# A change to a kernel

A Trainium2 kernel in raw Bass. Each change is traced through the code before it is run; then its result is given, and at the end why.

## The inputs

From the reference program:

~~~python
D_MODEL = 2048
BATCH = 1
SEQ = 1024
DEPTH = 1
D_MIX = D_MODEL
HEAD_DIM = 64
RWKV_WIDTH = D_MIX // 2
RWKV_HEADS = RWKV_WIDTH // HEAD_DIM
DECAY_LORA = 64
ICLR_LORA = 64
ATTN_WIDTH = D_MIX - RWKV_WIDTH
ATTN_Q_HEADS = ATTN_WIDTH // HEAD_DIM
GQA_GROUP = 8
ATTN_KV_HEADS = ATTN_Q_HEADS // GQA_GROUP
KV_WIDTH = ATTN_KV_HEADS * HEAD_DIM
WINDOW = 128
BLOCK = 128
RMS_EPS = 1e-5
LNX_EPS = 64e-5
NEG_INF = -1e30
RWKV_COLS = 4 * RWKV_WIDTH + DECAY_LORA + ICLR_LORA
ATTN_COLS = 2 * ATTN_WIDTH + 2 * KV_WIDTH
IN_COLS = RWKV_COLS + ATTN_COLS
kernel_name = "hymba_rwkv7_swa_sink_alibi_block"
_drawn_inputs = setup_inputs
def setup_inputs(seed: int = 0) -> dict:
    key = jax.random.key(seed)
    ks = jax.random.split(key, 20)
    f32 = jnp.float32
    L = DEPTH
    x = jax.random.normal(ks[0], (BATCH, SEQ, D_MODEL), f32)
    norm_gain = 1.0 + 0.05 * jax.random.normal(ks[1], (L, D_MODEL), f32)
    w_in = jax.random.normal(ks[2], (L, D_MODEL, IN_COLS), f32) * D_MODEL ** -0.5
    mu_rwkv = jax.random.uniform(ks[3], (L, RWKV_COLS), f32)
    w0 = jax.random.uniform(ks[4], (L, RWKV_WIDTH), f32, minval=-4.0, maxval=1.0)
    w_up = jax.random.normal(ks[5], (L, DECAY_LORA, RWKV_WIDTH), f32) * 0.5 * DECAY_LORA ** -0.5
    a0 = 0.5 * jax.random.normal(ks[6], (L, RWKV_WIDTH), f32)
    a_up = jax.random.normal(ks[7], (L, ICLR_LORA, RWKV_WIDTH), f32) * 0.5 * ICLR_LORA ** -0.5
    k_k = 0.85 + 0.05 * jax.random.normal(ks[8], (L, RWKV_WIDTH), f32)
    k_a = 1.0 + 0.05 * jax.random.normal(ks[9], (L, RWKV_WIDTH), f32)
    r_k = -0.04 + 0.02 * jax.random.normal(ks[10], (L, RWKV_HEADS, HEAD_DIM), f32)
    lnx_gain = 1.0 + 0.05 * jax.random.normal(ks[11], (L, RWKV_WIDTH), f32)
    lnx_bias = 0.01 * jax.random.normal(ks[12], (L, RWKV_WIDTH), f32)
    attn_sinks = 0.5 * jax.random.normal(ks[13], (L, ATTN_Q_HEADS), f32)
    w_out = jax.random.normal(ks[14], (L, D_MIX, D_MODEL), f32) * D_MIX ** -0.5
    final_gain = 1.0 + 0.05 * jax.random.normal(ks[15], (D_MODEL,), f32)
    return {"x": x, "norm_gain": norm_gain, "w_in": w_in, "mu_rwkv": mu_rwkv, "w0": w0,
            "w_up": w_up, "a0": a0, "a_up": a_up, "k_k": k_k, "k_a": k_a, "r_k": r_k,
            "lnx_gain": lnx_gain, "lnx_bias": lnx_bias, "attn_sinks": attn_sinks,
            "w_out": w_out, "final_gain": final_gain}
def setup_inputs(seed=0):
    import zlib
    import numpy as np
    out = dict(_drawn_inputs(seed))
    spreads = {}
    factors = {'w_up': 4.345,
     'k_k': 32.098,
     'k_a': 3.496,
     'r_k': 4.218,
     'lnx_gain': 3.563,
     'lnx_bias': 26.272,
     'attn_sinks': 6.888}
    for name, (base, spread) in spreads.items():
        noise = np.random.default_rng([zlib.crc32(name.encode()), seed]).standard_normal(out[name].shape)
        drawn = base * np.exp(spread * noise) if base else spread * noise
        out[name] = __import__('jax').numpy.asarray(drawn.astype(out[name].dtype))
    for name, factor in factors.items():
        out[name] = (out[name] * factor).astype(out[name].dtype)
    return out
~~~

## The kernel

This version passes the check below. Parts that the changes do not touch are left out, as marked.

~~~python
import math
from contextlib import ExitStack
import concourse.bass as bass
import numpy as np
from concourse import mybir
F32 = mybir.dt.float32
F32R = mybir.dt.float32r
U8 = mybir.dt.uint8
ALU = mybir.AluOpType
ACT = mybir.ActivationFunctionType
AX = mybir.AxisListType.X
P = 128
T = 1024
D = 2048
KC = D // P
HD = 64
PAIRS = 8
HEADS = 2 * PAIRS
LORA = 64
# ... lines 20 to 24 left out
C = 64
BT = 128
SUB = 32
SETS = 4
OWN = SUB // SETS
HALF = T // 2
SB = BT // 2
KEYS = BT + SB
NB = HALF // BT
NCH = HALF // C
BH = 2 * NB
# ... lines 36 to 42 left out
INTERVALS = 2 * PAIRS
# ... lines 44 to 49 left out
RAW, SPLIT, STAGE, SECOND = 3, 5, 5, 3
# ... lines 51 to 62 left out
def constants():
# ... lines 64 to 66 left out
    t["ident"] = (r == c)
    t["same_head"] = (r // HD == c // HD)
    t["mean"] = np.full((128, 128), 1.0 / D)
    s, u = r % C, np.arange(C)[None, :]
    t["amask"] = np.concatenate([s <= u, s < u, s < u, s <= u], axis=1)
    key = np.arange(KEYS)[None, :]
    d = BT + r % SB - key
    t["dist"] = np.where((d >= 0) & (d < BT), d, 1e33)
    t["dist0"] = np.where((d >= 0) & (d < BT) & (key + r - r % SB >= BT), d, 1e33)
# ... lines 76 to 88 left out
def quarter_at(gq):
    s, part_ = divmod(gq, 4)
    for first in IN_TURN:
        if first <= s < first + 2:
            part_, second = divmod(gq - 4 * first, 2)
            return first + second, part_
# ... lines 95 to 100 stand in the diff
    return slice(0, C) if c == 0 else slice(C, 2 * C)
def head_rows(hh):
    return slice(hh * HD, (hh + 1) * HD)
TURNS = ((0, 0), (1, 1), (0, 1), (1, 0))
def many(ap, n):
    return ap.unsqueeze(1).broadcast_to([ap.shape[0], n, ap.shape[1]])
def program(nc, io, scr):
    with ExitStack() as ctx:
# ... lines 109 to 124 left out
        own_stage = [sb(f"stage{i}", [P, HALF]) for i in range(3)]
# ... lines 126 to 128 left out
        decay = sb("decay", [P, NCH, C + 1])
# ... lines 130 to 143 left out
        qr = sb("qr", [P, NB, 4, C])
        v = sb("v", [P, HALF])
        q = sb("q", [P, HALF])
        sa = sb("sa", [P, HALF])
        gs = sb("gs", [P, HALF])
        bs = sb("bs", [P, HALF])
        kw = sb("kw", [P, 2, BT + T])
        va = sb("va", [P, 1 + T // BT, P])
        vs = sb("vs", [P, NB + 2, HD])
# ... lines 153 to 156 left out
        kkt, kkt_r = with_rounded("kkt", [P, BH, C])
# ... lines 158 to 160 left out
        xt = sb("xt", [P, BH, C])
        ym = sb("ym", [P, BH, C])
        zs, zs_r = with_rounded("zs", [P, BH, C])
        wr, wr_r = with_rounded("wr", [P, BH, C])
        score = sb("score", [P, 4, 2 * BT])
        pt = sb("pt", [P, 2, HALF])
        state = sb("state", [P, PAIRS, HD])
        states = sb("states", [P, NCH + 1, HD])
        sub_ident = sb("sub_ident", [P, SUB * OWN])
        y = ym[:].rearrange("p (b h) d -> p b h d", h=2)
        ysq = zs
        hs = wr[:].rearrange("p (b h) d -> p b h d", h=2)
        score_at = score[:].rearrange("p x t -> p (x t)")[:, 0:4 * KEYS]
# ... lines 174 to 179 stand in the diff
        sq = [a, s1]
        stage = [[own_stage[0][:], own_stage[1][:], own_stage[2][:], k, sw]] * 3
        kw_f = kw[:].rearrange("p v t -> p (v t)")
        stage.append([own_stage[0][:], own_stage[1][:], own_stage[2][:], kw_f[:, 0:HALF], kw_f[:, HALF:2 * HALF]])
        second = [late[:, i] for i in range(SECOND)]
        second_sq = [score[:, 0:2].rearrange("p f t -> p (f t)"), score[:, 2:4].rearrange("p f t -> p (f t)")]
        sq_sum = pt[:, 0]
# ... lines 187 to 189 left out
        flat = [z[:].rearrange("p b t -> p (b t)") for z in (xt, ym, zs, wr, kkt)]
# ... lines 191 to 193 left out
        xn = [[work[:, i] for i in range(8)] + [late[:, i] for i in range(8)],
              flat + [q[:], sa[:], gs[:], bs[:], score_f[:, 0], score_f[:, 1],
                      pt[:, 0], pt[:, 1]]]
        psum = ctx.enter_context(nc.psum_tensor("psum", [P, 8, HALF], F32))
# ... lines 198 to 201 left out
        x_landed = [sem(f"x_landed{i}") for i in range(STAGE)]
# ... lines 203 to 206 left out
        x_high, x_ready, x_squared, sq_used = sem("x_high"), sem("x_ready"), sem("x_squared"), sem("sq_used")
# ... lines 208 to 213 left out
        k_ready, squares, norm_done, inv_ready = sem("k_ready"), sem("squares"), sem("norm_done"), sem("inv_ready")
# ... lines 215 to 220 left out
        t_full, t_read, kkt_full, kkt_read = sem("t_full"), sem("t_read"), sem("kkt_full"), sem("kkt_read")
# ... lines 222 to 224 left out
        s_full, s_read, negmax = sem("s_full"), sem("s_read"), sem("negmax")
        p_ready, p_norm = sem("p_ready"), sem("p_norm")
        pt_full, pt_read = sem("pt_full"), sem("pt_read")
        o_full, mixa_ready, mixa_stored = sem("o_full"), sem("mixa_ready"), sem("mixa_stored")
# ... lines 229 to 246 left out
        def const(name):
            return cst[:, slice(*CONSTS[name])]
# ... lines 249 to 251 left out
        def current(gq):
            return [(j, gq - base(j)) for j in range(INTERVALS + 1) if 0 <= gq - base(j) < TAIL]
        def chunk_group(gq):
            for ph in range(1, 4):
                group, odd = divmod(gq - (4 * FIRST[ph] - 6), 2)
                if 0 <= group < 4 and not odd:
                    return ph, group
            return None
        with nc.Block() as block:
            @block.sync
            def _(sp):
# ... lines 263 to 268 left out
                def load_x(ph, c):
                    x = 16 * ph + c
                    if x >= STAGE:
                        sp.wait_ge(x_ready, x - STAGE + 1)
                    if ph == 0 and c >= STAGE:
# ... lines 274 to 279 stand in the diff
                    if ph < 2:
                        src = io["x_t"][c, :, cols]
                    else:
                        if c < PAIRS:
                            sp.wait_ge(mix_stored, 16 * (PAIRS * (ph - 2) + c + 1))
                        else:
                            sp.wait_ge(mixa_stored, 16 * (PAIRS * (ph - 2) + c - PAIRS + 1))
                        src = scr["MIX"][c, :, cols]
                    sp.dma_start(stage[ph][x % STAGE], src).then_inc(x_landed[x % STAGE], 16)
# ... lines 289 to 296 left out
                def recurrence(i, at):
                    if at == 2:
                        sp.wait_ge(a_read, 2 * i + 2)
                        blocks = scr["L"].rearrange("(x c m s t) -> x c s m t", x=2, c=2, s=SUB, t=SUB)
                        for x in range(2):
                            for c in range(2):
                                first = us_rows(c).start + SUB * x
                                sp.dma_start(blocks[x, c],
                                             am[first:first + SUB, :, :, c, 1 - c, SUB * x:SUB * (x + 1)].rearrange(
# ... lines 306 to 312 left out
                    if at == 12:
                        sp.wait_ge(inv_done, i + 1)
                        sp.dma_start(scr["X"].rearrange("(p f) -> p f", p=HD), sub_io[0:HD, 0]).then_inc(x_out, 16)
                        sp.wait_ge(sub_done, i + 1)
                        rows = scr["XT"].rearrange("(p j q s) -> q p j s", j=OWN, q=SETS, s=SUB)
                        for q_ in range(SETS):
                            sp.dma_start(rows[q_], sub_xt[q_::SETS]).then_inc(xt_out, 16)
                        sp.wait_ge(x_out, 16 * (i + 1))
                        columns = scr["X"].rearrange("(c m s j) -> c s m j", c=2, s=SUB, j=OWN)
                        for c in range(2):
                            first = us_rows(c).start
                            sp.dma_start(sub_io[first:first + SUB, 0].rearrange("s (m j) -> s m j", j=OWN), columns[c]
                                         ).then_inc(x_back, 16)
                    if at == 13:
                        sp.wait_ge(xt_out, SETS * 16 * (i + 1))
                        sp.wait_ge(u_full, 2 * i)
                        rows = scr["XT"].rearrange("(x m h t s) -> x h t m s", x=2, h=2, t=SUB, s=SUB)
                        for hh in range(2):
                            for x in range(2):
                                first = HD * hh + SUB * x
                                sp.dma_start(xt[first:first + SUB, :, SUB * x:SUB * (x + 1)], rows[x, hh]
                                             ).then_inc(xt_back, 16)
# ... lines 335 to 341 stand in the diff
                        sp.dma_start(scr["MIX"][n, :, cols], ym[:].rearrange("p m t -> p (m t)")
                                     ).then_inc(mix_stored, 16)
                def residual(u):
                    if u >= 2:
                        sp.wait_ge(tile_read, OUT0 + u - 1)
                    else:
                        sp.wait_ge(rkr_ready, INTERVALS)
                        sp.wait_ge(lora_done, 2 * INTERVALS)
                        sp.wait_ge(exps, INTERVALS)
                    h, t = divmod(u, KC)
# ... lines 352 to 403 left out
            def _(pool):
                count = [0]
                def then(ins):
                    ins.then_inc(pool_steps, 1)
                    count[0] += 1
                    pool.wait_ge(pool_steps, count[0])
                def inverses(i):
# ... lines 411 to 417 left out
                    for s in range(SUB - 1):
# ... lines 419 to 423 left out
                        rows = sub_x[:, s + 1:, 0:width]
# ... lines 425 to 433 left out
                def accumulate(u):
                    pool.wait_ge(c_squared, u + 1)
                    if u % KC == 0:
                        pool.wait_ge(t_full, 3 * INTERVALS)
                        pool.wait_ge(bonus_read, INTERVALS)
# ... lines 439 to 461 left out
            def _(act):
                def copy(dst, src, scale=1.0):
                    return nc.scalar.activation(dst, src, ACT.Copy, scale=scale)
                def high(gq):
# ... lines 466 to 468 left out
                    copy(w_hi[gq % SPLIT][:], w_raw[gq % RAW][:]).then_inc(w_high, 1)
                def slices(ph, group):
                    if ph:
                        act.wait_ge(w_used, 4 * (FIRST[ph] - 2) + 2 * group + 2)
                    for c in range(4 * group, 4 * group + 4):
                        x = 16 * ph + c
                        act.wait_ge(x_landed[x % STAGE], 16 * (x // STAGE + 1))
                        scale = par1[:, c:c + 1] if ph < 2 else 1.0
                        copy(x_hi[:, c], stage[ph][x % STAGE], scale).then_inc(x_high, 1)
                        if ph == 0:
                            if c >= 2:
                                act.wait_ge(sq_used, c - 1)
                            nc.scalar.activation(sq[c % 2], stage[0][x % STAGE], ACT.Square).then_inc(x_squared, 1)
# ... lines 482 to 504 left out
                def channels(j, at):
# ... lines 506 to 514 left out
                    if at == 3:
                        act.wait_ge(summed, j + 1)
                        nc.scalar.activation(decay[:, :, 1:C + 1], sw.rearrange("p (c t) -> p c t", t=C),
# ... lines 518 to 525 left out
                    if at == (20 if last_of_half(j) else 22):
                        act.wait_ge(rkr_ready, j + 1)
                        copy(zs_r[:], s1).then_inc(rkr_high, 1)
# ... lines 529 to 534 left out
                def exponentials(i, rnd):
                    act.wait_ge(negmax, 2 * i + rnd + 1)
                    for x in range(4):
                        nc.scalar.activation(prob[:, x], prob[:, x], ACT.Exp, bias=top[:, 1, x:x + 1],
                                             accum_out=top[:, 2, x:x + 1])
# ... lines 540 to 548 stand in the diff
                        for m in range(2):
                            act.wait_ge(t_full, 3 * i + m + 1)
                            copy(late[:, 4 + m], psum[:, 6 + m]).then_inc(t_read, 1)
                        act.wait_ge(t_full, 3 * i + 3)
                        for c in range(2):
                            ins = copy(late[vs_rows(c), 6 + c], psum[vs_rows(c), 2])
                        ins.then_inc(t_read, 1)
                    if at == 6:
                        for c in range(2):
                            act.wait_ge(z_full, i + 1)
                            ins = copy(zs[:, NB * c:NB * (c + 1)].rearrange("p b d -> p (b d)"),
                                       psum[:, 2 + c, 0:NB * C], -1.0)
                        ins.then_inc(z_read, 1)
                    if at == 7:
# ... lines 563 to 576 stand in the diff
                    if at == 25:
                        act.wait_ge(y_centred, i + 1)
                        if i < INTERVALS - 1:
                            act.wait_ge(bonus_done, i + 2)
                        nc.scalar.activation(ysq[:], ym[:], ACT.Square).then_inc(y_squared, 1)
                    if at == 27:
                        act.wait_ge(y_var, i + 1)
                        nc.scalar.activation(stat[:, 1], stat[:, 1], ACT.Sqrt, bias=eps[:, 1:2], scale=1.0 / HD
                                             ).then_inc(y_root, 1)
                def values_by_chunk(i):
                    act.wait_ge(u_full, 2 * i + 1)
                    for c, hh in TURNS:
                        us = us_rows(c)
                        ins = copy(uv[us, c, :, hh], psum[us, 4 + hh, 0:NB * C].rearrange("p (b d) -> p b d", b=NB))
                    ins.then_inc(u_read, 1)
                def chain(i, m):
                    act.wait_ge(state_full, NCH * i + m + 1)
                    dst = states[:, m + 1] if m < NCH - 1 else state[:, i % PAIRS]
                    copy(dst, psum[:, 6, m * HD:(m + 1) * HD], pc[:, i % 2, m:m + 1]).then_inc(state_new, 1)
                def square(u):
                    h, t = divmod(u, KC)
# ... lines 598 to 643 left out
            def _(dve):
                count = [0]
                def then(ins):
                    ins.then_inc(steps, 1)
                    count[0] += 1
                    dve.wait_ge(steps, count[0])
                def low(gq):
# ... lines 651 to 653 left out
                def slices(ph, group):
                    for c in range(4 * group, 4 * group + 4):
# ... lines 656 to 658 left out
                        if ph < 2:
                            ins = nc.vector.scalar_tensor_tensor(x_lo[:, c], src, par1[:, c:c + 1], hi,
                                                                 ALU.mult, ALU.subtract)
                        else:
                            ins = nc.vector.tensor_tensor(x_lo[:, c], src, hi, ALU.subtract)
                        ins.then_inc(x_ready, 1)
# ... lines 665 to 684 left out
                def prepare(gq):
# ... lines 686 to 706 left out
                    if at == 8:
# ... lines 708 to 710 left out
                        cols = slice(BT + h * HALF, BT + (h + 1) * HALF)
# ... lines 712 to 720 left out
                def channels(j, at):
# ... lines 722 to 732 left out
                    if at == 7:
                        dve.wait_ge(exps, j + 1)
                        nc.vector.tensor_copy(pc[:, j % 2], decay[:, :, C])
                        dve.wait_ge(sigma_a, j + 1)
                        dve.wait_ge(t_full, 3 * j)
                        then(nc.vector.scalar_tensor_tensor(sw, k, p(n, "k_k"), a, ALU.mult, ALU.mult))
                        then(nc.vector.tensor_tensor(
                            kb[:, :, 1:3].rearrange("p b s t -> p b (s t)"), sw.rearrange("p (b t) -> p b t", b=NB),
                            grow.rearrange("p (b t) -> p b t", b=NB), ALU.mult))
                    if at == 8:
                        then(nc.vector.tensor_scalar(a, a, 1.0, p(n, "k_a"), ALU.subtract, ALU.mult))
                        then(nc.vector.scalar_tensor_tensor(a, a, 1.0, k, ALU.add, ALU.mult))
                        then(nc.vector.tensor_tensor(kb[:, :, 0:4:3], a.rearrange(chunks, b=NB, c=2),
                                                     grow.rearrange(chunks, b=NB, c=2), ALU.mult))
# ... lines 747 to 750 left out
                    if at == 12:
                        dve.wait_ge(s_full, 2 * j)
                        read_tile(tile_of(j, Q_T), q[:], HD ** -0.5)
# ... lines 754 to 756 left out
                        dve.sem_inc(squares_split, 1)
                    if at == 14:
                        dve.wait_ge(norm_done, j + 1)
                        then(nc.vector.tensor_scalar(grow, psum[:, 3], 1e-24, None, ALU.max))
                        dve.sem_inc(inv_ready, 1)
# ... lines 762 to 768 stand in the diff
                                qr[:, :, 2 - c], k.rearrange(chunks, b=NB, c=2)[:, :, c],
                                decay[:, :, 0:C].rearrange("p (b c) t -> p b c t", c=2)[:, :, c], ALU.mult)
                        then(ins)
                        dve.sem_inc(kk_read, 1)
                    if at == (23 if last_of_half(j) else 16):
                        read_tile(tile_of(j, GA_T), g)
                        dve.sem_inc(ga_ready, 1)
                    if at == (25 if last_of_half(j) else 22):
                        dve.wait_ge(ga_sig, j + 1)
                        dve.wait_ge(mixa_stored, 16 * j)
                        then(nc.vector.tensor_tensor(sa[:], g, sig, ALU.mult))
# ... lines 780 to 789 left out
                    if at == (19 if last_of_half(j) else 21):
                        then(nc.vector.tensor_tensor(
                            qr[:, :, 0:4:3], r.rearrange(chunks, b=NB, c=2),
                            decay[:, :, 1:C + 1].rearrange("p (b c) t -> p b c t", c=2), ALU.mult))
                        then(nc.vector.scalar_tensor_tensor(s1, r, p(n, "r_k"), a, ALU.mult, ALU.mult))
                        dve.sem_inc(rkr_ready, 1)
                    if at == 24:
                        dve.wait_ge(bonus_done, j + 1)
                        then(nc.vector.tensor_tensor(r, v[:], psum[:, 3], ALU.mult))
# ... lines 799 to 808 left out
                def masked(i, half):
                    dve.wait_ge(a_full, 2 * i + half + 1)
                    for hh in range(2):
                        bank = (6, 4)[half] + hh
                        ins = nc.vector.tensor_tensor(
# ... lines 814 to 817 left out
                def softmax_scores(i, rnd):
                    h, n = divmod(i, PAIRS)
                    dve.wait_ge(s_full, 2 * i + rnd + 1)
                    if rnd:
                        dve.wait_ge(pt_full, 2 * i + 1)
                    for hh in range(2):
                        slope = 2.0 ** (-8.0 * (2 * n + hh + 1) / HEADS)
                        for bb in range(2):
                            dist = const("dist0" if h == 0 and rnd == 0 and bb == 0 else "dist")
                            ins = nc.vector.scalar_tensor_tensor(
                                prob[:, 2 * bb + hh], dist, -slope, psum[:, (6, 4)[rnd] + hh,
                                                              bb * KEYS:(bb + 1) * KEYS],
                                ALU.mult, ALU.add)
                    then(ins)
                    dve.sem_inc(s_read, 1)
                def softmax_top(i, rnd):
# ... lines 834 to 837 left out
                    then(nc.vector.scalar_tensor_tensor(top[:, 1].rearrange(pairs, h=2),
                                                        top[:, 0].rearrange(pairs, h=2), -1.0, sink,
                                                        ALU.mult, ALU.min))
# ... lines 841 to 843 left out
                def softmax_norm(i, rnd):
                    dve.wait_ge(p_ready, 2 * i + rnd + 1)
                    then(nc.vector.tensor_tensor(part[:], top[:, 2], top[:, 3], ALU.add))
                    then(nc.vector.reciprocal(part[:], part[:]))
                    for x in range(4):
                        ins = nc.vector.tensor_scalar(prob[:, x], prob[:, x], part[:, x:x + 1], None, ALU.mult)
                    then(ins)
                    dve.sem_inc(p_norm, 1)
                def between_blocks(i):
                    h, n = divmod(i, PAIRS)
                    kv = slice((n // 4) * HD, (n // 4 + 1) * HD)
# ... lines 855 to 869 stand in the diff
                    if lev == 0:
                        dve.wait_ge(mix_stored, 16 * i)
                    for x in range(2):
                        part_ = psum[:, 4 + x, 0:NB * SUB].rearrange("p (b t) -> p b t", b=NB)
                        if lev == 0:
                            ins = nc.vector.tensor_copy(ym[:, NB * x:NB * (x + 1), 0:SUB], part_)
                        else:
                            for c in range(2):
                                first = us_rows(c).start
                                ins = nc.vector.tensor_scalar(xt[HD * x:HD * x + SUB, NB * c:NB * (c + 1), SUB:],
                                                              part_[first:first + SUB], -1.0, None, ALU.mult)
                    then(ins)
                    dve.sem_inc(lev_read, 1)
                def keys_by_chunk(i):
                    dve.wait_ge(u_full, 2 * i + 2)
                    for hh in range(2):
                        ins = nc.vector.tensor_copy(wr[:, hh::2],
                                                    psum[:, 6 + hh, 0:NB * C].rearrange("p (b d) -> p b d", b=NB))
                    then(ins)
                    dve.sem_inc(wr_read, 1)
                def transition(i):
                    dve.wait_ge(mg_full, i + 1)
                    dve.wait_ge(mt_zero, i + 1)
                    for c in range(2):
                        for hh in range(2):
                            rows = slice(hh * HD, (hh + 1) * HD)
                            ins = nc.vector.tensor_tensor(
                                mt[rows, c::2, rows], many(const("ident")[rows, rows], NB),
                                psum[rows, 4 + c, 0:NB * HD].rearrange("p (b t) -> p b t", b=NB), ALU.subtract)
                    then(ins)
                    dve.sem_inc(mt_ready, 1)
                    for c in range(2):
                        ins = nc.vector.tensor_tensor(
                            gt[:, :, c], qr[:, :, 3 * c],
                            psum[:, 4 + c, NB * HD:2 * NB * HD].rearrange("p (b t) -> p b t", b=NB), ALU.subtract)
                    then(ins)
                    dve.sem_inc(gt_ready, 1)
                def centre(i):
                    spread = [P, BH, HD]
                    then(nc.vector.tensor_reduce(stat[:, 0], ym[:], AX, ALU.add))
                    then(nc.vector.tensor_scalar(stat[:, 0], stat[:, 0], -1.0 / HD, None, ALU.mult))
                    then(nc.vector.tensor_tensor(ym[:], ym[:], stat[:, 0].unsqueeze(2).broadcast_to(spread),
                                                 ALU.add))
                    dve.sem_inc(y_centred, 1)
                def recurrence(i, at):
                    if at == 5:
                        softmax_scores(i, 0)
                    if at == 6:
                        softmax_top(i, 0)
                    if at == 9:
# ... lines 920 to 934 stand in the diff
                        dve.wait_ge(y_full, i + 1)
                        dve.wait_ge(h_read, i + 1)
                        for hh in range(2):
                            ins = nc.vector.tensor_tensor(
                                y[:, :, hh], psum[:, 4 + hh, 0:NB * HD].rearrange("p (b d) -> p b d", b=NB),
                                hs[:, :, hh], ALU.add)
                        then(ins)
                        dve.sem_inc(y_read, 1)
                    if at == 26:
                        dve.wait_ge(y_squared, i + 1)
                        then(nc.vector.tensor_reduce(stat[:, 1], ysq[:], AX, ALU.add))
                        dve.sem_inc(y_var, 1)
                    if at == 27:
                        spread = [P, BH, HD]
                        dve.wait_ge(y_root, i + 1)
                        then(nc.vector.reciprocal(stat[:, 1], stat[:, 1]))
                        then(nc.vector.tensor_tensor(ym[:], ym[:], stat[:, 1].unsqueeze(2).broadcast_to(spread),
                                                     ALU.mult))
                        dve.sem_inc(y_norm, 1)
                    if at == 33:
                        dve.wait_ge(yt_full, i + 1)
                        mix = ym[:].rearrange("p m t -> p (m t)")
                        then(nc.vector.tensor_tensor(mix, psum[:, 2], gs[:], ALU.mult))
                        dve.sem_inc(yt_read, 1)
                        then(nc.vector.tensor_tensor(mix, mix, bs[:], ALU.add))
                        dve.sem_inc(mix_ready, 1)
                def add(u):
                    h, t = divmod(u, KC)
                    dve.wait_ge(w_used, done(OUT0 + u))
                    dve.wait_ge(xin_landed[u % 2], 16 * (u // 2 + 1))
                    if u == KC:
                        dve.wait_ge(mix_stored, 16 * INTERVALS)
                    nc.vector.tensor_tensor(xn[h][t], psum[:, (OUT0 + u) % 2], x_in[u % 2], ALU.add
                                            ).then_inc(tile_read, 1)
# ... lines 969 to 1039 left out
            def _(pe):
                def turn(dst, src):
                    return nc.tensor.transpose(dst, src, const("ident"))
                def quarter(gq, between):
# ... lines 1044 to 1047 left out
                    for kk in range(QK):
                        c = QK * part_ + kk
                        if s in FIRST:
                            pe.wait_ge(x_ready, 16 * FIRST.index(s) + c + 1)
                        if kk == 2:
                            between()
                        cols = slice(kk * P, (kk + 1) * P)
                        for wt, xx in ((w_hi, x_hi), (w_hi, x_lo), (w_lo, x_hi)):
                            mm = nc.tensor.matmul(psum[:, s % 2], wt[gq % SPLIT][:, cols], xx[:, c],
# ... lines 1057 to 1060 left out
                        if s == 0:
# ... lines 1062 to 1064 left out
                            nc.tensor.matmul(psum[:, 2], const("mean"), sq[c % 2], start=(c == 0), stop=(c == KC - 1)
                                             ).then_inc(sq_used, 1)
                def channels(j, at):
                    if at == 1:
                        h = j // PAIRS
                        pe.wait_ge(up_landed[j % 2], 16 * (j // 2 + 1))
                        pe.wait_ge(lora_ready, 2 * h + 2)
                        pe.wait_ge(rooted, h + 1)
# ... lines 1073 to 1079 stand in the diff
                            rows = slice(x * LORA, (x + 1) * LORA)
                            nc.tensor.matmul(psum[:, 2 + x], lora_up[j % 2][rows, :], lora[rows, :],
                                             start=True, stop=True).then_inc(lora_done, 1)
                    if at == 4 and j % PAIRS == 0:
                        h = j // PAIRS
                        pe.wait_ge(va_raw, h + 1)
                        pe.wait_ge(sigma_a, j + 1)
                        for b in range(NB):
                            mm = turn(psum[:, 3, b * P:(b + 1) * P], raw[:, 1 + b * P:1 + (b + 1) * P])
                        mm.then_inc(va_full, 1)
                    if at == 9:
# ... lines 1091 to 1096 left out
                        nc.tensor.matmul(psum[:, 3], heads_r[:], wr_r[:], start=False, stop=True
                                         ).then_inc(norm_done, 1)
# ... lines 1099 to 1104 left out
                def products(i, half):
# ... lines 1106 to 1111 left out
                    for bb in range(2):
                        b = 2 * half + bb
                        for c in range(2):
                            for hh in range(2):
                                rows = slice(hh * HD, (hh + 1) * HD)
                                dst = psum[:, (6, 4)[half] + hh, (2 * bb + c) * P:(2 * bb + c + 1) * P]
                                mm = nc.tensor.matmul(
                                    dst.rearrange("p (x t) -> p x t", t=C),
                                    kb[rows, b, 2 * c:2 * c + 2].rearrange("p s t -> p (s t)"),
                                    qr[rows, b, c::2], start=True, stop=True)
                    mm.then_inc(a_full, 1)
                def turns(i):
                    pe.wait_ge(a_read, 2 * i + 2)
                    if i < INTERVALS - 1:
                        pe.wait_ge(sigma_w, i + 2)
                    for m in range(2):
                        for f in range(4):
                            b, c = 2 * m + f // 2, f % 2
                            mm = turn(psum[:, 6 + m, f * P:(f + 1) * P],
                                      kb[:, b, 2 * c:2 * c + 2].rearrange("p s t -> p (s t)"))
                        mm.then_inc(t_full, 1)
# ... lines 1133 to 1147 stand in the diff
                        pe.wait_ge(t_read, 3 * i + 2)
                    for bb in range(2):
                        b = 2 * rnd + bb
                        for sub, hh in TURNS:
                            rows, first = head_rows(hh), b * BT + sub * SB
                            mm = nc.tensor.matmul(psum[sub * SB:(sub + 1) * SB, (6, 4)[rnd] + hh,
                                                       bb * KEYS:(bb + 1) * KEYS],
                                                  q[rows, first:first + SB],
                                                  kw[rows, n // 4, h * HALF + first:h * HALF + first + KEYS],
# ... lines 1157 to 1197 stand in the diff
                        for c, hh in TURNS:
                            mm = nc.tensor.matmul(psum[head_rows(hh), bank + c, b * C:(b + 1) * C], lhs(b, c, hh),
                                                  rhs(b, c, hh), start=True, stop=True, skip_group_check=True)
                    return mm
                def from_heads(bank, lhs, rhs):
                    for b in range(NB):
                        for c, hh in TURNS:
                            rows, m = head_rows(hh), NB * c + b
                            mm = nc.tensor.matmul(psum[us_rows(c), bank + hh, b * C:(b + 1) * C], lhs[rows, m],
                                                  rhs[rows, m], start=True, stop=True, skip_group_check=True)
                    return mm
                def under(i):
                    for b in range(NB):
                        for c, hh in TURNS:
                            us, out = us_rows(c).start, HD * hh + SUB
                            mm = nc.tensor.matmul(
# ... lines 1214 to 1216 left out
                                start=True, stop=True, skip_group_check=True)
                    mm.then_inc(lev_full, 1)
                def corner(i):
                    for b in range(NB):
                        for c, hh in TURNS:
                            rows, out, m = slice(HD * hh + SUB, HD * (hh + 1)), us_rows(c).start, NB * c + b
                            mm = nc.tensor.matmul(psum[out:out + SUB, 4 + hh, b * SUB:(b + 1) * SUB],
                                                  ym[rows, m, 0:SUB], xt[rows, m, SUB:],
                                                  start=True, stop=True, skip_group_check=True)
                    mm.then_inc(lev_full, 1)
                def recurrence(i, at):
# ... lines 1228 to 1232 left out
                    if at == 5:
                        scores(i, 0)
                        scores(i, 1)
                        pe.wait_ge(t_read, 3 * i + 3)
                        if i == PAIRS - 1:
                            pe.wait_ge(va_read, 2)
                        mm = from_chunks(2, lambda b, c, hh: am[vs_rows(c), b, hh, c, 1 - c],
                                         lambda b, c, hh: uv[vs_rows(c), c, b, hh])
# ... lines 1241 to 1256 stand in the diff
                    if at == 17:
                        pe.wait_ge(lev_read, 2 * i + 1)
                        pe.wait_ge(xt_back, 4 * 16 * (i + 1))
# ... lines 1260 to 1265 stand in the diff
                        pe.wait_ge(u_read, i + 1)
                        pe.wait_ge(wr_read, i + 1)
                        for b in range(NB):
                            for hh in range(2):
                                rows = slice(hh * HD, (hh + 1) * HD)
                                for c in range(2):
                                    us = us_rows(c)
                                    nc.tensor.matmul(psum[rows, 4 + c, b * HD:(b + 1) * HD], wr[us, 2 * b + hh],
                                                     kbt[us, b, c, rows], start=True, stop=True,
                                                     skip_group_check=True)
                                    mm = nc.tensor.matmul(
                                        psum[rows, 4 + c, (NB + b) * HD:(NB + b + 1) * HD], wr[us, 2 * b + hh],
                                        am[us, b, hh, c, c], start=True, stop=True, skip_group_check=True)
                        mm.then_inc(mg_full, 1)
                        for b in range(NB):
                            for c in range(2):
                                for hh in range(2):
                                    rows = slice(hh * HD, (hh + 1) * HD)
                                    mm = nc.tensor.matmul(psum[rows, 6, (2 * b + c) * HD:(2 * b + c + 1) * HD],
                                                          kbt[:, b, c, rows], uv[:, c, b, hh],
                                                          start=(b == 0 and c == 0), stop=False,
                                                          skip_group_check=True)
                        for b in range(NB):
                            for hh in range(2):
                                for c in range(2):
                                    mm = nc.tensor.matmul(psum[vs_rows(c), 7, (2 * b + hh) * HD:(2 * b + hh + 1) * HD],
                                                          am[:, b, hh, c, c], uv[:, c, b, hh],
                                                          start=True, stop=True, skip_group_check=True)
# ... lines 1294 to 1296 left out
                    if at == 24:
                        pe.wait_ge(gt_ready, i + 1)
                        for b in range(NB):
                            for c in range(2):
                                for hh in range(2):
                                    rows = slice(hh * HD, (hh + 1) * HD)
# ... lines 1303 to 1313 left out
                def chain(i, m):
# ... lines 1315 to 1318 left out
                    nc.tensor.matmul(psum[:, 6, m * HD:(m + 1) * HD], mt[:, m], states[:, m], start=False, stop=True,
                                     skip_group_check=True).then_inc(state_full, 1)
                for gq in range(QUARTERS):
# ... lines 1322 to 1326 left out
                    if gq == 31:
                        pe.wait_ge(sq_added, KC)
                        nc.tensor.matmul(psum[:, 4], const("mean"), sq_sum, start=True, stop=True).then_inc(ms_done, 1)
# ... lines 1330 to 1387 left out
def kernel(**inputs):
# ... lines 1389 to 1394 left out
    scr = {name: nc.dram_tensor(f"scratch_{name}", shape, F32).ap() for name, shape in SCRATCH.items()}
# ... lines 1396 to 1399 left out
~~~

## The check

Each version is built for the chip and then run in the instruction-level simulator with its race detector on. The run must end, and the outputs must be finite and agree with the reference within bounds. A version can fail by a data race, a semaphore race, a deadlock, NaN or inf, wrong values, a read of memory that it has not written, or a refusal by the build. The simulator fills memory that was never written with NaN and refuses most reads of bytes that still belong to an earlier tile.

## Change 1, to the kernel above

~~~diff
--- before.py
+++ after.py
@@ -95,6 +95,10 @@
     return s, part_
 def done(s):
     return 4 * s + (7 if s in IN_TURN else 4)
+def values_before(ph):
+    return (0, PAIRS - 1, INTERVALS - 1, INTERVALS)[ph]
+def slices_before(i):
+    return 1 + (i >= values_before(1)) + (i >= values_before(2))
 def us_rows(c):
     return slice(C, 2 * C) if c == 0 else slice(0, C)
 def vs_rows(c):
@@ -174,6 +178,8 @@
         prob = score_at.rearrange("p (x t) -> p x t", t=KEYS)
         mt = score[:].rearrange("p f (m k) -> p (f m) k", m=2)
         gt = pt[:, 0].rearrange("p (b c t) -> p b c t", b=NB, c=2)
+        turned = [[own_stage[0][:, 0:2 * KEYS], own_stage[1][:, 0:2 * KEYS]],
+                  [pt[:, 0, 0:2 * KEYS], pt[:, 1, 0:2 * KEYS]]]
         sub_x = sub_io[:, 0].rearrange("p (s j) -> p s j", j=OWN)
         sub_xt = sub_io[:, 1].rearrange("p (j s) -> p j s", s=SUB)
         x32 = sub_io[:, 0].rearrange("p (m t) -> p m t", t=SUB)
@@ -274,6 +280,8 @@
                         sp.wait_ge(x_squared, c - STAGE + 1)
                     if ph in (1, 2) and x % STAGE >= 3:
                         sp.wait_ge(kk_read, PAIRS * ph)
+                    if ph and x % STAGE < 3:
+                        sp.wait_ge(o_full, values_before(ph))
                     if ph == 3:
                         sp.wait_ge(s_full, 2 * INTERVALS)
                     cols = slice((ph % 2) * HALF, (ph % 2 + 1) * HALF)
@@ -335,7 +343,7 @@
                     h, n = divmod(i, PAIRS)
                     cols = slice(h * HALF, (h + 1) * HALF)
                     if at == 20:
-                        sp.wait_ge(mixa_ready, 2 * i + 2)
+                        sp.wait_ge(mixa_ready, i + 1)
                         sp.dma_start(scr["MIX"][PAIRS + n, :, cols], sa[:]).then_inc(mixa_stored, 16)
                     if at == 35:
                         sp.wait_ge(mix_ready, i + 1)
@@ -540,9 +548,20 @@
                     nc.scalar.activation(top[:, 3], part[:], ACT.Exp).then_inc(p_ready, 1)
                 def turned_p(i, rnd):
                     act.wait_ge(pt_full, 2 * i + rnd + 1)
-                    act.wait_ge(o_full, 2 * i + rnd)
-                    copy(pt[:, 0, 0:2 * KEYS], psum[:, 6, 0:2 * KEYS])
-                    copy(pt[:, 1, 0:2 * KEYS], psum[:, 7, 0:2 * KEYS]).then_inc(pt_read, 1)
+                    if rnd == 0:
+                        act.wait_ge(o_full, i)
+                        act.wait_ge(x_ready, KC * slices_before(i))
+                    copy(turned[rnd][0], psum[:, 6, 0:2 * KEYS])
+                    copy(turned[rnd][1], psum[:, 7, 0:2 * KEYS]).then_inc(pt_read, 1)
+                def turned_kk(i, rnd):
+                    act.wait_ge(kkt_full, 2 * i + rnd + 1)
+                    if i < INTERVALS - 1:
+                        act.wait_ge(norm_done, i + 2)
+                    for c, hh in TURNS:
+                        m = NB * c + 2 * rnd
+                        ins = copy(kkt[head_rows(hh), m:m + 2],
+                                   psum[us_rows(c), 6:8, 2 * KEYS + hh * HD:2 * KEYS + (hh + 1) * HD])
+                    ins.then_inc(kkt_read, 1)
                 def recurrence(i, at):
                     if at == 3:
                         act.wait_ge(t_full, 3 * i + 1)
@@ -563,14 +582,12 @@
                         exponentials(i, 0)
                     if at == 9:
                         turned_p(i, 0)
+                        turned_kk(i, 0)
                     if at == 11:
-                        act.wait_ge(kkt_full, i + 1)
-                        if i < INTERVALS - 1:
-                            act.wait_ge(norm_done, i + 2)
-                        copy(kkt[:].rearrange("p m d -> p (m d)"), psum[:, 7]).then_inc(kkt_read, 1)
                         exponentials(i, 1)
                     if at == 14:
                         turned_p(i, 1)
+                        turned_kk(i, 1)
                     if at == 19:
                         act.wait_ge(h_full, i + 1)
                         copy(wr[:].rearrange("p m d -> p (m d)"), psum[:, 7]).then_inc(h_read, 1)
@@ -762,7 +779,7 @@
                     if at == (14 if last_of_half(j) else 19):
                         then(nc.vector.reciprocal(grow, grow))
                     if at == (16 if last_of_half(j) else 20):
-                        dve.wait_ge(kkt_full, j)
+                        dve.wait_ge(kkt_full, 2 * j)
                         then(nc.vector.scalar_tensor_tensor(k, k, p(n, "k_k"), grow, ALU.mult, ALU.mult))
                         for c in range(2):
                             ins = nc.vector.tensor_tensor(
@@ -855,15 +872,14 @@
                     if n == 0:
                         dve.wait_ge(va_read, h + 1)
                         dve.wait_ge(pool_inited, 1)
-                    dve.wait_ge(o_full, 2 * i)
+                    dve.wait_ge(o_full, i)
                     skip = 1 - h
                     nc.vector.tensor_copy(vs[0:SB, 1 + skip:NB + 2], va[SB:BT, NB * h + skip:NB * (h + 1) + 1, kv])
                     then(nc.vector.tensor_copy(vs[SB:BT, skip:NB + 1], va[0:SB, NB * h + skip:NB * (h + 1) + 1, kv]))
                     dve.sem_inc(vs_ready, 1)
-                def attended(i, rnd):
-                    dve.wait_ge(o_full, 2 * i + rnd + 1)
-                    cols = slice(rnd * 2 * BT, (rnd + 1) * 2 * BT)
-                    then(nc.vector.tensor_tensor(sa[:, cols], sa[:, cols], psum[:, (6, 2)[rnd], 0:2 * BT], ALU.mult))
+                def attended(i):
+                    dve.wait_ge(o_full, i + 1)
+                    then(nc.vector.tensor_tensor(sa[:], sa[:], psum[:, 2], ALU.mult))
                     dve.sem_inc(mixa_ready, 1)
                 def level(i, lev):
                     dve.wait_ge(lev_full, 2 * i + lev + 1)
@@ -920,15 +936,13 @@
                         softmax_scores(i, 1)
                     if at == 10:
                         softmax_top(i, 1)
-                    if at == 11:
-                        attended(i, 0)
                     if at == 12:
                         softmax_norm(i, 1)
                     if at == 17:
                         level(i, 1)
                         then(nc.vector.tensor_copy(states[:, 0], state[:, i % PAIRS]))
                     if at == 18:
-                        attended(i, 1)
+                        attended(i)
                     if at == 19:
                         transition(i)
                     if at == 24:
@@ -1073,7 +1087,7 @@
                         pe.wait_ge(inv_ready, j)
                         pe.wait_ge(bonus_read, j)
                         if j >= 2:
-                            pe.wait_ge(mixa_ready, 2 * (j - 1))
+                            pe.wait_ge(mixa_ready, j - 1)
                         if j >= 3:
                             pe.wait_ge(yt_read, PAIRS - 1 if j == PAIRS else j - 2)
                         for x in range(2):
@@ -1133,15 +1147,6 @@
                     for b in range(NB):
                         mm = turn(psum[:, 2, b * P:(b + 1) * P], v[:, b * P:(b + 1) * P])
                     mm.then_inc(t_full, 1)
-                def turn_kk(i):
-                    for m in range(BH):
-                        c, b = divmod(m, NB)
-                        for hh in range(2):
-                            rows = head_rows(hh)
-                            mm = nc.tensor.matmul(psum[rows, 7, m * C:(m + 1) * C], qr[rows, b, 2 - c],
-                                                  const("ident")[rows, rows], start=True, stop=True,
-                                                  skip_group_check=True)
-                    mm.then_inc(kkt_full, 1)
                 def scores(i, rnd):
                     h, n = divmod(i, PAIRS)
                     if rnd == 0:
@@ -1157,41 +1162,45 @@
                                                   start=True, stop=True, skip_group_check=True)
                     mm.then_inc(s_full, 1)
                 def turn_p(i, rnd):
+                    pe.wait_ge(s_read, 2 * i + 1)
+                    if rnd:
+                        pe.wait_ge(pt_read, 2 * i + 1)
+                        pe.wait_ge(kkt_read, 2 * i + 1)
+                    for bb in range(2):
+                        mm = turn(psum[:, 6 + bb, 3 * P:4 * P],
+                                  qr[:, 2 * rnd + bb, 1:3].rearrange("p s t -> p (s t)"))
+                    mm.then_inc(kkt_full, 1)
                     pe.wait_ge(p_norm, 2 * i + rnd + 1)
-                    if rnd:
-                        pe.wait_ge(mixa_ready, 2 * i + 1)
-                        pe.wait_ge(kkt_read, i + 1)
                     for bb in range(2):
                         for f in range(3):
                             mm = turn(psum[:, 6 + bb, f * P:(f + 1) * P],
                                       score_at[:, bb * 2 * KEYS + f * P:bb * 2 * KEYS + (f + 1) * P])
                     mm.then_inc(pt_full, 1)
-                def values(i, rnd):
+                def values(i):
                     h, n = divmod(i, PAIRS)
                     kv = slice((n // 4) * HD, (n // 4 + 1) * HD)
-                    pe.wait_ge(pt_read, 2 * i + rnd + 1)
+                    pe.wait_ge(pt_read, 2 * i + 2)
                     pe.wait_ge(vs_ready, i // 4 + 1)
-                    def add(bb, sub, hh, keys, f, first, last):
+                    def add(b, sub, hh, keys, f, first, last):
                         nonlocal mm
-                        at = bb * BT + sub * SB
-                        mm = nc.tensor.matmul(psum[head_rows(hh), (6, 2)[rnd], at:at + SB], keys,
-                                              pt[keys_rows[f][hh], bb, f * P + sub * SB:f * P + (sub + 1) * SB],
+                        at = b * BT + sub * SB
+                        mm = nc.tensor.matmul(psum[head_rows(hh), 2, at:at + SB], keys,
+                                              turned[b // 2][b % 2][keys_rows[f][hh],
+                                                                    f * P + sub * SB:f * P + (sub + 1) * SB],
                                               start=first, stop=last, skip_group_check=True)
                     mm = None
                     every, low, high = slice(0, BT), slice(0, SB), slice(SB, BT)
                     keys_rows = ((every, None), (low, high), (None, every))
-                    for bb in range(2):
-                        b = 2 * rnd + bb
+                    for b in range(NB):
                         own = NB * h + b + 1
                         for sub in range(2):
-                            add(bb, sub, 0, vs[:, b + 1] if sub else va[:, own - 1, kv], 0, bb + sub == 0, False)
-                            add(bb, sub, 1, va[:, own, kv] if sub else vs[:, b + 1], 2, bb + sub == 0, False)
-                    for bb in range(2):
-                        b = 2 * rnd + bb
+                            add(b, sub, 0, vs[:, b + 1] if sub else va[:, own - 1, kv], 0, b + sub == 0, False)
+                            add(b, sub, 1, va[:, own, kv] if sub else vs[:, b + 1], 2, b + sub == 0, False)
+                    for b in range(NB):
                         own = NB * h + b + 1
                         for sub in range(2):
-                            add(bb, sub, 0, vs[low, b + 2] if sub else va[low, own, kv], 1, False, True)
-                            add(bb, sub, 1, va[high, own - 1, kv] if sub else vs[high, b], 1, False, True)
+                            add(b, sub, 0, vs[low, b + 2] if sub else va[low, own, kv], 1, False, True)
+                            add(b, sub, 1, va[high, own - 1, kv] if sub else vs[high, b], 1, False, True)
                     mm.then_inc(o_full, 1)
                 def from_chunks(bank, lhs, rhs):
                     for b in range(NB):
@@ -1241,16 +1250,13 @@
                         mm.then_inc(z_full, 1)
                     if at == 9:
                         turn_p(i, 0)
-                    if at == 11:
-                        values(i, 0)
-                        turn_kk(i)
                     if at == 14:
                         turn_p(i, 1)
                     if at == 16:
                         if i:
                             pe.wait_ge(yt_read, i)
                         pe.wait_ge(z_read, i + 1)
-                        values(i, 1)
+                        values(i)
                         pe.wait_ge(s_read, 2 * i + 2)
                         pe.wait_ge(x_back, 2 * 16 * (i + 1))
                         under(i)
@@ -1260,6 +1266,7 @@
                         corner(i)
                     if at == 18:
                         pe.wait_ge(lev_read, 2 * i + 2)
+                        pe.wait_ge(kkt_read, 2 * i + 2)
                         from_heads(4, xt, zs).then_inc(u_full, 1)
                         from_heads(6, xt, kkt).then_inc(u_full, 1)
                     if at == 19:
~~~

### Trace

1. Hunks in order.
- `values_before` gives 0, 7, 15, 16; `slices_before(i)` gives 1 for i<7, 2 for 7..14, 3 for 15.
- `turned`: round 0 in `own_stage[0]`, `own_stage[1]`; round 1 in `pt`; 384 columns each.
- `load_x`: new `o_full` wait before loads into slots 0 to 2.
- SP store of `sa`: `mixa_ready` now counts once per interval.
- ACT `turned_p` waits on `o_full` and `x_ready`; new `turned_kk` reads banks 6:8, columns 384 to 511, writes `kkt`.
- ACT schedule: `turned_kk` at 9 and 14; the bank 7 copy at 11 goes.
- DVE `kkt_full` wait becomes `2 * j`.
- `between_blocks` waits `o_full >= i`; `attended` runs once, on bank 2.
- DVE schedule: `attended` at 18 only.
- PE `mixa_ready` wait becomes `j - 1`.
- `turn_kk` removed.
- `turn_p` transposes `qr[:, b, 1:3]` into banks 6, 7; `values` runs once into bank 2.
- PE schedule: step 11 emptied; `kkt_read` wait at 18.

2. Counts per interval. `kkt_full` 2, `kkt_read` 2, `pt_full` 2, `pt_read` 2, `o_full` 1, `mixa_ready` 1. For i=0, `values` needs `pt_read >= 2` and step 18 needs `kkt_read >= 2`; for i=15 both need 32, the totals. DVE at j=5 needs `kkt_full >= 10`, both rounds of interval 4, which guards its rewrite of `qr[:, :, 2 - c]`. SP at i=15 needs `mixa_ready >= 16`. PE at j=2 needs 1, the old meaning of `2 * (j - 1)`. Each semaphore has one incrementing engine, so the counts agree.

3. Layout of `kkt`. The transposed source has column `s*64 + t`, with s=0 slot 1 and s=1 slot 2. Slot `2 - c` holds chunk c, so chunk 0 lands on partitions 64 to 127 and chunk 1 on 0 to 63, which is `us_rows(c)`. Output columns are `hh*64 + d`. The old matmul put `qr[rows, b, 2-c]` transposed at `head_rows(hh)`, `m = NB*c + b`. The new copy writes m = 4c + 2rnd + bb from bank 6+bb: rounds 0 and 1 give m 0..3 for c=0 and 4..7 for c=1. Both sides are [64, 2, 64]. The bank step as a later dimension is the case that the Trainium skill, "SBUF — State Buffer", reports as landing in the next bank of the same partition. For (c,hh) = (0,0) and (1,1) the copy moves 64 partitions up or down, with both starts at 0 or 64; `values_by_chunk` does not shift, while the DVE `level` does, and whether the builder limits this on ACT is not printed.

4. Bank 2 in `values`. Columns reach `3*128 + 64 + 64 = 512`, one bank. `start` is set at b=0, sub=0 for each head, clearing the bits on that head's two quadrants. Other first-loop matmuls find clear bits on fresh columns and overwrite; the second loop adds. `pe.wait_ge(z_read, i + 1)` and `yt_read` precede it. The index `turned[b // 2][b % 2]` maps b=2 to `pt[:, 0]`, block 2 of round 1, as intended.

5. Overwriting banks 6, 7 with the new transposes. In round 0 the banks held scores, read by `softmax_scores(i, 0)`; `pe.wait_ge(s_read, 2*i + 1)` covers it. In round 1 both ACT readers are covered by `pt_read >= 2i+1` and `kkt_read >= 2i+1`. The removed `mixa_ready >= 2i+1` guarded bank 6 values, which no longer exist. At 18, `from_heads(6, ...)` follows `kkt_read >= 2i+2`.

6. Can ACT read the banks while PE still writes them? `kkt_full` rises before the probability transposes are issued, so `turned_kk` alone would collide. It is issued after `turned_p`, whose `act.wait_ge(pt_full, 2i+rnd+1)` holds the ACT queue until the last transpose completes; the Trainium skill, "TensorE: Matmul & The Clock Gate", states that matmuls end in program order. No other engine reads banks 6, 7 between 9 and 14 now that `attended(i, 0)` is gone. The bank is quiet when ACT reads.

7. Is `qr[:, b, 1:3]` still the chunk keys at 9 and 14? The writer is DVE at 20 (or 16), followed by `kk_read`; PE's `products` of the same interval reads `qr`, and `s_read` comes from the same DVE later in its program. The next writer waits `kkt_full >= 2j`, which now arrives at step 14 of interval j-1 instead of 11. Could that wait close a cycle? PE's step 14 needs `kkt_read >= 2i+1`, which needs `norm_done >= i+2`, a PE increment at channels step 9 of j = i+1. `products(i)` must follow channels step 20 of i, so recurrence steps run well behind channels steps of i. `channels(j)` step 7 waits `t_full >= 3j`, produced near recurrence step 2 or 3 of j-1, which suggests an offset of about 4 at most: recurrence 9 meets channels 9 to 13, recurrence 14 meets 14 to 18. Channels 9 precedes or ties; DVE 20 follows. The step 16 of `last_of_half(j)` is the tight case, and `base` and the main loops are left out.

8. Writing `kkt` in two halves. Readers of the previous content include `from_heads(6, xt, kkt)` of i-1, complete before `pt_full` of i by PE order, and the norm matmul behind `norm_done >= i+2`. The reader in i waits for all of it at 18.

9. `own_stage` sharing. Phase ph loads x = 16ph..16ph+15; `x_ready >= 16(ph+1)` means DVE has consumed them all, and ACT's own copies feed DVE through `hi`; in phase 0 its squares feed PE through `sq`. For i=0..6 ACT waits 16, and phase 1 loads into slots 0..2 wait `o_full >= 7`, after `values(6)`. For i=7 ACT waits 32; i=7..14 run before phase 2 loads, which wait `o_full >= 15`. For i=15 ACT waits 48; phase 3 loads wait 16. Between intervals `o_full >= i` guards the rewrite. Writes and DMA loads are thus mutually exclusive.

10. Can step 9 deadlock? Phase 1 slices need `values(6)` from PE, and ACT's `turned_p(7, 0)` needs those slices, partly done by ACT itself. Passing lines place things: slots 3, 4 wait `kk_read >= 8` (channels 7, step 16, concurrent with recurrence 6 near step 12 to 16), so phase 1 slices already fall about when `values(6)` is issued at 16, and an interval before `turned_p(7, 0)`. Phase 3 waits `s_full >= 32`, inside recurrence 15, and it needs `mix_stored` up to interval 15's step 35 for c=7; c=0 (x=48, slot 3) is free of the new wait, c=2 (x=50, slot 0) needs `values(15)`. If ACT's `slices(3, 0)` stood before `turned_p(15, 1)`, it would hang; `FIRST` is left out. The first slot below 3 in phase 1 is x=16, group 0, with the same dependence on order.

11. `pt` in round 1 has no `o_full` wait on ACT, but round 0's wait on the same queue covers `values(i-1)`. `gt = pt[:, 0]` is written at 19 after `mg_full`, later than `values(i)` on PE, and read at 24, before the next `pt_full`. `attended` guards `sa` and bank 2 through `mixa_ready`.

12. Weighing. No printed line yields a certain fault. The possible ones, in order met: a refusal of the shifted ACT copy, then a cycle through `o_full` and the phase loads, the latter resting on omitted lines. The riskiest new access is ACT's write into `own_stage`, closed by `act.wait_ge(x_ready, KC * slices_before(i))` and `sp.wait_ge(o_full, values_before(ph))`. The forecast is a pass.

Verdict before the run: it passes the check (chance of passing: 62 in 100).

### Result

The version passed the check. It also gave the right result on a Trainium2 chip.

## Why change 1 passed

A near version failed with a data race:

~~~text
PsumBankConflict: PSUM bank conflict (core 0): Activation READ(psum) and the earlier PE WRITE(psum) both use PSUM bank 6, partitions 0-31, and nothing orders them: the earlier instruction is PE instruction #636 and engine Activation is only synchronized with PE instructions through #635.
Prior Instruction I-13758 :  PE Matmult out=[dt.float32@psum_set+3456:[[4096, 128], [1, 128]]] in=[dt.float32@cst_set:[[1024, 128], [1, 128]], dt.float32@qr_set+64:[[1024, 128], [1, 128]]] start_tensor_calc=True stop_tensor_calc=True is_transpose=True tile_size=(128, 128) tile_position=(0, 0) 
[cut]
~~~

From that version to this one:

~~~diff
--- before.py
+++ after.py
@@ -1163,8 +1163,13 @@
                     mm.then_inc(s_full, 1)
                 def turn_p(i, rnd):
-                    pe.wait_ge(p_norm, 2 * i + rnd + 1)
+                    pe.wait_ge(s_read, 2 * i + 1)
                     if rnd:
                         pe.wait_ge(pt_read, 2 * i + 1)
                         pe.wait_ge(kkt_read, 2 * i + 1)
+                    for bb in range(2):
+                        mm = turn(psum[:, 6 + bb, 3 * P:4 * P],
+                                  qr[:, 2 * rnd + bb, 1:3].rearrange("p s t -> p (s t)"))
+                    mm.then_inc(kkt_full, 1)
+                    pe.wait_ge(p_norm, 2 * i + rnd + 1)
                     for bb in range(2):
                         for f in range(3):
@@ -1172,8 +1177,4 @@
                                       score_at[:, bb * 2 * KEYS + f * P:bb * 2 * KEYS + (f + 1) * P])
                     mm.then_inc(pt_full, 1)
-                    for bb in range(2):
-                        mm = turn(psum[:, 6 + bb, 3 * P:4 * P],
-                                  qr[:, 2 * rnd + bb, 1:3].rearrange("p s t -> p (s t)"))
-                    mm.then_inc(kkt_full, 1)
                 def values(i):
                     h, n = divmod(i, PAIRS)
~~~

The tightest place is PSUM banks 6 and 7, where `turn_p` now puts two kinds of transposes: probabilities in columns 0 to 383 and `qr[:, 2 * rnd + bb, 1:3]` in columns 384 to 511. ACT's `turned_p` starts reading both banks after `act.wait_ge(pt_full, 2 * i + rnd + 1)`. The Trainium skill, "PSUM — Partial Sum Buffer", states that two engines collide on one bank and quadrant even at disjoint columns, so, with `pt_full` as `turned_p`'s only guard against them here, the round's PE writes into those banks must precede the `pt_full` increment unless they wait for ACT's reads.

Here it does: the `qr` transposes are issued first, and `mm.then_inc(pt_full, 1)` sits on the round's last transpose. Matmuls complete in program order, as step 6 noted. `turned_kk` follows that wait on ACT's queue.

The near version issued the `qr` transposes after `pt_full`. Its message names the write: a transpose from `qr_set+64` (slot 1 of block 0) to `psum_set+3456`, which is 6 × 512 + 384, bank 6. It is PE instruction #636, while ACT is synchronized only through #635; in the near code the transpose that carries `pt_full` directly precedes this write. The message is cut before it prints the reader. The first ACT read of bank 6 after the `pt_full` wait is `copy(turned[rnd][0], psum[:, 6, 0:2 * KEYS])`, and `turned_kk` waits on `kkt_full`, which covers the write.

Moved ahead of `p_norm`, the new writes needed another guard against DVE reading scores in those banks: `pe.wait_ge(s_read, 2 * i + 1)`. The near version lacked this wait because its `p_norm` wait came first; no run of the new order without it is shown.

The trace in hindsight. Step 6 decided it, tying ACT's reads to `pt_full` on the last transpose; step 5 closed the `s_read` side. Step 6 framed the danger as `turned_kk` reading early; the near run showed the reverse order failing, which the same fact closes.

Steps 7 and 10 rested on left-out `base`, `FIRST` and the main loops; step 7's offset of about 4 was a guess. The result settles both cycles (no deadlock) and step 3's doubt: the ACT copy shifted by 64 partitions builds and gave right values on the chip.

To carry over. When a second PE output is packed into spare columns of a PSUM bank and quadrant that another engine reads, check that the semaphore the first reader waits on is attached to the last PE write into that bank before the read, or to a later PE matmul or transpose; disjoint columns do not protect it. If the new write moves ahead of an existing wait, check which earlier reader of the bank that wait was covering.
